# A change to a kernel

A Trainium2 kernel in Tile. Each change is traced through the code before it is run; then its result is given, and at the end why.

## The inputs

From the reference program:

~~~python
D_MODEL = 1024
BATCH = 1
SEQ = 1024
DEPTH = 1
DEC_BATCH = 1
DEC_SEQ = 64
PAST_LEN = 512
CHUNK = 64
Q_BLOCK = 128
EPS = 1e-6
MLA_HEADS = 4
Q_LORA = 384
KV_LORA = 256
QK_NOPE = 128
QK_ROPE = 64
QK_DIM = QK_NOPE + QK_ROPE
V_DIM = 128
ROPE_THETA = 10000.0
MLA_WIDTH = MLA_HEADS * V_DIM
GLA_HEADS = 4
GLA_DK = 64
GLA_DV = 128
GLA_GATE_RANK = 16
GLA_TAU = 16.0
GLA_WIDTH = GLA_HEADS * GLA_DV
MIX_WIDTH = MLA_WIDTH + GLA_WIDTH
IN_SPLITS = (Q_LORA, KV_LORA, QK_ROPE, GLA_HEADS * GLA_DK, GLA_HEADS * GLA_DK, GLA_WIDTH, GLA_GATE_RANK, GLA_WIDTH)
IN_COLS = Q_LORA + KV_LORA + QK_ROPE + 2 * GLA_HEADS * GLA_DK + GLA_WIDTH + GLA_GATE_RANK + GLA_WIDTH
D_FF = 4 * D_MODEL
kernel_name = 'hymba_mla_gla_adaln_stream_step'
_drawn_inputs = setup_inputs
def setup_inputs(seed: int = 0) -> dict:
    key = jax.random.key(seed)
    ks = jax.random.split(key, 28)
    def nrm(k, shape, s):
        return jax.random.normal(k, shape, jnp.float32) * s
    def gain(k, shape):
        return 1.0 + 0.02 * jax.random.normal(k, shape, jnp.float32)
    return {
        'x_prompt': nrm(ks[0], (BATCH, SEQ, D_MODEL), 1.0),
        'x_sample': nrm(ks[1], (DEC_BATCH, DEC_SEQ, D_MODEL), 1.0),
        'cache_mla_latent': nrm(ks[2], (DEPTH, DEC_BATCH, PAST_LEN, KV_LORA), 1.0),
        'cache_mla_krope': nrm(ks[3], (DEPTH, DEC_BATCH, PAST_LEN, QK_ROPE), 1.0),
        'state_gla': nrm(ks[4], (DEPTH, DEC_BATCH, GLA_HEADS, GLA_DK, GLA_DV), 1.0),
        'c_prompt': nrm(ks[5], (BATCH, D_MODEL), 1.0),
        'c_sample': nrm(ks[6], (DEC_BATCH, D_MODEL), 1.0),
        'w_ada': nrm(ks[7], (DEPTH, D_MODEL, 6 * D_MODEL), D_MODEL ** -0.5),
        'b_ada': nrm(ks[8], (DEPTH, 6 * D_MODEL), 0.02),
        'g_norm1': gain(ks[9], (DEPTH, D_MODEL)),
        'w_in': nrm(ks[10], (DEPTH, D_MODEL, IN_COLS), D_MODEL ** -0.5),
        'g_q_lora': gain(ks[11], (DEPTH, Q_LORA)),
        'w_uq': nrm(ks[12], (DEPTH, Q_LORA, MLA_HEADS * QK_DIM), Q_LORA ** -0.5),
        'g_kv_lora': gain(ks[13], (DEPTH, KV_LORA)),
        'w_ukv': nrm(ks[14], (DEPTH, KV_LORA, MLA_HEADS * (QK_NOPE + V_DIM)), KV_LORA ** -0.5),
        'g_q_head': gain(ks[15], (DEPTH, QK_DIM)),
        'g_k_head': gain(ks[16], (DEPTH, QK_DIM)),
        'w_gate_up': nrm(ks[17], (DEPTH, GLA_GATE_RANK, GLA_HEADS * GLA_DK), GLA_GATE_RANK ** -0.5),
        'b_gate_up': nrm(ks[18], (DEPTH, GLA_HEADS * GLA_DK), 0.1),
        'g_gla_out': gain(ks[19], (DEPTH, GLA_WIDTH)),
        'w_out': nrm(ks[20], (DEPTH, MIX_WIDTH, D_MODEL), MIX_WIDTH ** -0.5),
        'g_norm2': gain(ks[21], (DEPTH, D_MODEL)),
        'w_up': nrm(ks[22], (DEPTH, D_MODEL, D_FF), D_MODEL ** -0.5),
        'w_down': nrm(ks[23], (DEPTH, D_FF, D_MODEL), D_FF ** -0.5),
    }
def setup_inputs(seed=0):
    import zlib
    import numpy as np
    out = dict(_drawn_inputs(seed))
    spreads = {}
    factors = {'cache_mla_krope': 4.311,
     'g_norm1': 3.115,
     'g_q_lora': 24.199,
     'g_kv_lora': 7.148,
     'g_q_head': 25.071,
     'g_k_head': 23.158,
     'g_gla_out': 22.333,
     'g_norm2': 10.261}
    for name, (base, spread) in spreads.items():
        noise = np.random.default_rng([zlib.crc32(name.encode()), seed]).standard_normal(out[name].shape)
        drawn = base * np.exp(spread * noise) if base else spread * noise
        out[name] = __import__('jax').numpy.asarray(drawn.astype(out[name].dtype))
    for name, factor in factors.items():
        out[name] = (out[name] * factor).astype(out[name].dtype)
    return out
~~~

## The kernel

This version passes the check below. Parts that the changes do not touch are left out, as marked.

~~~python
from contextlib import ExitStack
import numpy as np
import concourse.bass as bass
import concourse.tile as tile
from concourse import mybir
from concourse.masks import make_identity
from concourse._compat import with_exitstack
F32 = mybir.dt.float32
F32R = mybir.dt.float32r
I32 = mybir.dt.int32
AF = mybir.ActivationFunctionType
ALU = mybir.AluOpType
AX = mybir.AxisListType
PSUM = bass.MemoryType.PSUM
DRAM = bass.MemoryType.DRAM
P = 128
D = 1024
KT = D // P
SEQ = 1024
DEC = 64
PAST = 512
TOK = SEQ + DEC
H = 4
FF = 4096
EPS = 1e-6
NEG = -3.0e38
TILES = [(i * P, P) for i in range(8)] + [(SEQ, DEC)]
HT = TOK // 2
CHUNKS = [(0, 384), (384, 384), (768, 320)]
SCALE = 192 ** -0.5
def f32(ap):
    return ap.bitcast(F32)
# ... lines 33 to 35 left out
def interleave(gens, rest=()):
    t = 0.0
    streams = [g if isinstance(g, Stream) else Stream(g) for g in gens]
    for s in streams:
        s.ready = 0.0
    while any(s not in rest for s in streams):
        able = [s for s in streams if s.cond is None or s.cond()]
        assert able, "streams wait for each other"
        ready = [s for s in able if s.ready <= t]
        if not ready:
            t = min(s.ready for s in able)
            continue
        s = ready[0]
        try:
            pe, wait, s.cond = next(s.gen)
            t += pe
            s.ready = t + wait
        except StopIteration:
            s.cond = None
            streams.remove(s)
@with_exitstack
def layer(ctx: ExitStack, tc: tile.TileContext, I, O):
    nc = tc.nc
    ACT, DVE, POOL, PE, SP = nc.scalar, nc.vector, nc.gpsimd, nc.tensor, nc.sync
    const = ctx.enter_context(tc.tile_pool(reuse_waits="tile", name="const", bufs=1))
    dram = ctx.enter_context(tc.tile_pool(name="dram", bufs=1, space=DRAM))
    psA = ctx.enter_context(tc.tile_pool(name="psA", bufs=4, space=PSUM))
    psT = ctx.enter_context(tc.tile_pool(name="psT", bufs=2, space=PSUM))
    psG = ctx.enter_context(tc.tile_pool(name="psG", bufs=2, space=PSUM))
    def mm_bank():
        return psA.tile([P, 512], F32, name="mm")
    def tp_bank():
        return psT.tile([P, 512], F32, name="tp")
    def g_bank():
        return psG.tile([P, 512], F32, name="g")
    def mm3(out, ah, al, bh, bl, first, last):
        PE.matmul(out, lhsT=ah, rhs=bh, start=first, stop=False)
        PE.matmul(out, lhsT=ah, rhs=bl, start=False, stop=False)
# ... lines 74 to 79 stand in the diff
                       ("g_q_lora", 3), ("g_kv_lora", 2), ("g_gla_out", 4)):
        ACT.dma_start(vs[row:row + rows], I[name].rearrange("a (r p) -> (a r) p", p=P))
        row += rows
    ACT.dma_start(vs[89:90], I["g_q_head"][:, 0:P])
    ACT.dma_start(vs[90:91], I["g_k_head"][:, 0:P])
    ident = const.tile([P, P], F32, name="ident")
    make_identity(nc, ident)
    mhalf = const.tile([P, 4], F32, name="mhalf")
    POOL.memset(mhalf, -0.5)
    scT = const.tile([P, KT, 32], F32, name="scT")
    POOL.memset(scT, 0.0)
    ones = const.tile([P, P], F32, name="ones")
    POOL.memset(ones, 1.0)
    def rstd(out, ss, n, w, inv, eps=EPS):
        POOL.tensor_scalar(out=out, in0=ss, scalar1=inv, scalar2=eps, op0=ALU.mult, op1=ALU.add)
        POOL.tensor_tensor(out=out, in0=out, in1=mhalf[:n, :w], op=ALU.pow)
    vT = const.tile([P, 91], F32, name="vT")
    pv = tp_bank()
    PE.transpose(pv[:, 0:91], vs, ident[:91, :91])
    DVE.tensor_copy(vT, pv[:, 0:91])
    cT, g1T, g2T, bT = vT[:, 0:16], vT[:, 16:24], vT[:, 24:32], vT[:, 32:80]
    gqlT, gkvT, gglT, gqhT, gkhT = vT[:, 80:83], vT[:, 83:85], vT[:, 85:89], vT[:, 89:90], vT[:, 90:91]
    ACT.activation(scT[:, :, 0:2], cT.rearrange("p (s k) -> p k s", s=2), AF.Silu)
    tc.keep_in_program_order(ACT.preload_act_table_set("natural_log_exp_and_others"))
    modT = const.tile([P, 6, KT, 2], F32, name="modT")
    G12 = const.tile([P, 2, KT, 2], F32, name="G12")
    kraw = const.tile([P, 13, 64], F32, name="kraw")
    mscq = const.tile([P, 9], F32, name="mscq")
    cq_d = dram.tile([P, 3, TOK], F32, name="cq_d")
    lat_d = dram.tile([P, 2, TOK], F32, name="lat_d")
# ... lines 110 to 117 stand in the diff
            was[k] = wpool.tile([P, D], F32, name=tag)
            SP.dma_start(was[k], I["w_ada"][k * P:(k + 1) * P, m * D:(m + 1) * D])
        for k in range(ahead):
            load(k)
        acc = None
        for k in range(KT):
            yield 0, 3500, None
            if acc is None:
                acc = bank()
            for j in range(4):
                PE.matmul(acc[32 * j:32 * j + 32, 0:256], lhsT=scT[:, k, :], rhs=was[k][:, 256 * j:256 * (j + 1)],
                          start=(k == 0), stop=(k == KT - 1), tile_position=(0, 32 * j))
            if k + ahead < KT:
                load(k + ahead)
# ... lines 132 to 140 stand in the diff
            PE.transpose(tp[:, hf * P:(hf + 1) * P], ms[:, hf * P:(hf + 1) * P], ident)
        src = tp[:, 0:256].rearrange("p (h j r) -> p j h r", h=2, r=32)[:, :, :, 0:2]
        bia = bT[:, 8 * m:8 * m + 8].rearrange("p (j h s) -> p j h s", h=2, s=1).broadcast_to([P, 4, 2, 2])
        DVE.tensor_tensor(out=modT[:, m].rearrange("p (j h) s -> p j h s", h=2), in0=src, in1=bia, op=ALU.add)
        if m in (1, 4):
            i, gT = (0, g1T) if m == 1 else (1, g2T)
            DVE.tensor_scalar(out=G12[:, i], in0=modT[:, m], scalar1=1.0, scalar2=None, op0=ALU.add)
            DVE.tensor_tensor(out=G12[:, i], in0=G12[:, i],
                              in1=gT.rearrange("p (k s) -> p k s", s=1).broadcast_to([P, KT, 2]), op=ALU.mult)
        yield 300, 0, None
    def normed_T(xt, xn, n, sm, put):
        st = sm.tile([P, 2], F32, name="st")
        ACT.activation(xn[:n], xt[:n], AF.Square, accum_out=st[:n, 0:1])
        rstd(st[:n, 1:2], st[:n, 0:1], n, 1, 1.0 / D)
        DVE.tensor_scalar(out=xn[:n], in0=xt[:n], scalar1=st[:n, 1:2], scalar2=None, op0=ALU.mult)
        yield 0, 3500, None
        for half in range(2):
            tp = tp_bank()
            for k in range(4):
                kt = 4 * half + k
                PE.transpose(tp[:, k * P:k * P + n], xn[:n, kt * P:(kt + 1) * P], ident[:n, :n])
            put(half, heads(tp)[:, :, :n])
            yield 450, 0, None
    wctx = ctx.enter_context(ExitStack())
    wp = wctx.enter_context(tc.tile_pool(reuse_waits="tile", name="wp", bufs=2, side="right"))
    rawp = wctx.enter_context(tc.tile_pool(reuse_waits="tile", name="rawp", bufs=3, side="right"))
    groups = {}
    def load_group(key, src, nk, n, step=2, after=None):
        if after is not None:
            yield 0, 0, after
        wh = wp.tile([P, nk, n], F32R, name="wh")
        wl = wp.tile([P, nk, n], F32R, name="wl")
        units = [(k, min(step, nk - k)) for k in range(0, nk, step)]
        raws = {}
        def load(u):
            k, kn = units[u]
            raws[u] = rawp.tile([P, kn, n], F32, name="raw")
            SP.dma_start(raws[u], src[k * P:(k + kn) * P].rearrange("(k p) n -> p k n", p=P))
        for u in range(min(3, len(units))):
            load(u)
        yield 0, 4000, None
        for u, (k, kn) in enumerate(units):
            ACT.copy(wh[:, k:k + kn], raws[u])
            DVE.tensor_tensor(out=wl[:, k:k + kn], in0=raws[u], in1=f32(wh[:, k:k + kn]), op=ALU.subtract)
            if u + 3 < len(units):
                load(u + 3)
            yield 0, 1500, None
        groups[key] = (wh, wl)
    done = set()
    def has(*keys):
        return lambda: all(k in done or k in groups for k in keys)
    hctx = ctx.enter_context(ExitStack())
    hpool = hctx.enter_context(tc.tile_pool(reuse_waits="tile", name="hpool", bufs=1, side="right"))
    hh = hpool.tile([P, KT, TOK], F32R, name="hh")
    hl = hpool.tile([P, KT, TOK], F32R, name="hl")
    with ExitStack() as dctx:
        wap = dctx.enter_context(tc.tile_pool(reuse_waits="tile", name="wap", bufs=5))
        xq = dctx.enter_context(tc.tile_pool(reuse_waits="tile", name="xq", bufs=2))
        sm = dctx.enter_context(tc.tile_pool(reuse_waits="tile", name="sm", bufs=3))
        hf = xq.tile([P, KT, TOK], F32, name="hf", bufs=1)
        def x_tiles():
            for i, (off, n) in enumerate(TILES):
                xt = xq.tile([P, D], F32, name="xt", bufs=3)
                SP.dma_start(xt[:n], I["x_sample"] if i == 8 else I["x_prompt"][off:off + n])
                xn = xq.tile([P, D], F32, name="xn")
                def put(half, src):
                    eng = ACT.copy if half else DVE.tensor_copy
                    eng(hf[:, 4 * half:4 * half + 4, off:off + n], src)
# ... lines 209 to 213 left out
        for (c0, cn) in CHUNKS:
            for kt in range(KT):
# ... lines 216 to 219 left out
                cs = slice(c0, c0 + cn)
# ... lines 221 to 224 left out
    def attn_pool(name, bufs):
        return actx.enter_context(tc.tile_pool(reuse_waits="tile", name=name, bufs=bufs))
# ... lines 227 to 229 left out
    with ExitStack() as gctx:
        big = gctx.enter_context(tc.tile_pool(reuse_waits="tile", name="big", bufs=1))
        gw = gctx.enter_context(tc.tile_pool(reuse_waits="tile", name="gw", bufs=2))
        sm = gctx.enter_context(tc.tile_pool(reuse_waits="tile", name="smg", bufs=2))
# ... lines 234 to 260 left out
        def loader():
            for j, (key, a, b) in enumerate(GROUPS):
                after = None if j < 2 else has("end " + GROUPS[j - 2][0])
                yield from load_group(key, w_in_cols(a, b), 8, b - a, after=after)
                if j in (1, 3, 5, 6):
                    yield from mod_vec({1: 2, 3: 3, 5: 4, 6: 5}[j], rawp, "raw", dp, mm_bank, 3)
            yield from load_group("UK", I["w_ukv"], 2, 1024, step=1, after=has("end Q1"))
            yield from load_group("UQ", I["w_uq"], 3, 768, step=1, after=has("end D1"))
        def columns(key, m, c0, cn):
            wh, wl = groups[key]
            ms = slice(P * m, P * m + P)
# ... lines 272 to 277 left out
        def rows(key, off, n, w):
            wh, wl = groups[key]
# ... lines 280 to 285 left out
        def main():
# ... lines 287 to 316 left out
                    a = gw.tile([P, 384], F32, name="sq")
# ... lines 318 to 337 left out
            def sums(g, c, cn, sq):
                pm = g_bank()
# ... lines 340 to 342 left out
                for j0, j1, n in ((0, 3, P),) if c < 2 else ((0, 2, P), (2, 3, DEC)):
                    dst = mscq[:n, 3 * c + j0:3 * c + j1]
# ... lines 345 to 348 left out
            for g, key in enumerate(("Q0", "Q0", "Q1")):
                yield 0, 0, has(key)
                for c, (c0, cn) in enumerate(CHUNKS):
                    ps = yield from columns(key, g % 2, c0, cn)
                    sq = gw.tile([P, 384], F32, name="sq")
# ... lines 354 to 398 left out
        def gla():
            rot = 0
            tail = None
            for i, (off, n) in enumerate(TILES):
# ... lines 403 to 436 left out
                be = sm.tile([P, 2], F32, name="be")
# ... lines 438 to 447 left out
                dg = sm.tile([P, 4], F32, name="dg")
# ... lines 449 to 457 left out
                for lv, hf in enumerate(halves):
# ... lines 459 to 479 left out
                    if lv == 2:
# ... lines 481 to 494 left out
                        if i >= 7:
                            dst = O["st_s"] if smp else O["st_p"]
# ... lines 497 to 519 left out
                def tail(off=off, n=n, og=og):
# ... lines 521 to 523 left out
                    mo = gw.tile([P, H, P], F32, name="mog", bufs=1)
# ... lines 525 to 531 left out
        weights, lats = Stream(loader()), Stream(latents())
        interleave([weights, gla(), main(), lats], rest=(weights, lats))
# ... lines 534 to 545 left out
        POOL.tensor_tensor(out=tab.rearrange("p t c d -> p (t c) d"), in0=tabk.rearrange("p t c d -> p (t c) d"),
                           in1=grow[:, w:w + 1].broadcast_to([P, 16, 64]), op=ALU.mult)
# ... lines 548 to 554 left out
    def get_T(pool, src, nb, off, n, tag):
        raw = pool.tile([P, nb, P], F32, name=tag, bufs=1)
# ... lines 557 to 562 left out
        POOL.tensor_tensor(out=cl[:, :, :n], in0=raw[:, :, :n], in1=f32(ch[:, :, :n]), op=ALU.subtract)
        return ch, cl
    def keys_values(lh, ll, ki, tab, n, kv, slot):
        ukh, ukl = groups["UK"]
        kn = kw.tile([P, H, P], F32, name="kn")
# ... lines 568 to 572 left out
        DVE.tensor_tensor(out=a[:n, 0], in0=kraw[:n, ki], in1=tabk[:n, tab, 0], op=ALU.mult)
        POOL.tensor_tensor(out=t_[:n, 0], in0=kraw[:n, ki], in1=tabk[:n, tab, 1], op=ALU.mult)
        DVE.tensor_tensor(out=R[:n, 0, :, 0:32], in0=a[:n, :, 0:32].broadcast_to([n, 2, 32]),
                          in1=t_[:n, :, 32:64].broadcast_to([n, 2, 32]), op=ALU.subtract)
        POOL.tensor_tensor(out=R[:n, 0, :, 32:64], in0=a[:n, :, 32:64].broadcast_to([n, 2, 32]),
                           in1=t_[:n, :, 0:32].broadcast_to([n, 2, 32]), op=ALU.add)
# ... lines 579 to 590 left out
        POOL.tensor_scalar(out=ss[:n, 0:4], in0=ss[:n, 0:4], scalar1=ss[:n, 8:9], scalar2=None, op0=ALU.add)
        rstd(ss[:n, 4:8], ss[:n, 0:4], n, 4, 1.0 / 192)
        rs = ss[:n, 4:8].rearrange("p (h o) -> p h o", o=1).broadcast_to([n, H, P])
        DVE.tensor_tensor(out=kn[:n], in0=kn[:n], in1=rs, op=ALU.mult)
        POOL.tensor_tensor(out=kr[:n], in0=R[:n].rearrange("p t d c -> p t (d c)").broadcast_to([n, H, P]),
                           in1=rs, op=ALU.mult)
        cs = slice(P * slot, P * slot + n)
        yield 0, 4500, None
        tp = heads(tp_bank())
# ... lines 600 to 602 left out
        DVE.scalar_tensor_tensor(out=kv.kl[:, :, cs], in0=tp[:, :, :n], scalar=gkhT, in1=f32(kv.kh[:, :, cs]),
                                 op0=ALU.mult, op1=ALU.subtract)
        yield 450, 800, None
        tp = heads(tp_bank())
# ... lines 607 to 609 left out
        DVE.tensor_tensor(out=kv.kr[64:P, :, cs], in0=tp[64:P, :, :n], in1=f32(kv.kr[64:P, :, cs]), op=ALU.subtract)
        yield 450, 0, None
    qts = {}
    def queries(i, ch, cl_, n, tab):
# ... lines 614 to 624 left out
        sq = qw.tile([P, 192], F32, name="qsq", bufs=1)
        for hd in range(H):
            ACT.activation(sq[:n], qn[:n, hd], AF.Square, accum_out=ss[:n, hd:hd + 1])
        POOL.tensor_scalar(out=ss[:n, 4:8], in0=ss[:n, 0:4], scalar1=192.0 / 192 ** 2, scalar2=epsq[:n, i:i + 1],
                           op0=ALU.mult, op1=ALU.add)
        POOL.tensor_tensor(out=ss[:n, 4:8], in0=ss[:n, 4:8], in1=mhalf[:n], op=ALU.pow)
        POOL.tensor_scalar(out=ss[:n, 0:4], in0=ss[:n, 4:8], scalar1=SCALE, scalar2=None, op0=ALU.mult)
        POOL.tensor_scalar(out=ss[:n, 4:8], in0=ss[:n, 4:8], scalar1=-SCALE, scalar2=None, op0=ALU.mult)
        a = qw.tile([P, H, 64], F32, name="qa", bufs=1)
        t_ = qw.tile([P, H, 64], F32, name="qt", bufs=1)
        cs = tabq[:n, tab:tab + 1, 0].broadcast_to([n, H, 64])
        sn = tabq[:n, tab:tab + 1, 1].broadcast_to([n, H, 64])
        POOL.tensor_tensor(out=a[:n], in0=qn[:n, :, P:192], in1=cs, op=ALU.mult)
        DVE.tensor_tensor(out=t_[:n], in0=qn[:n, :, P:192], in1=sn, op=ALU.mult)
# ... lines 639 to 646 left out
        tp = heads(tp_bank())
# ... lines 648 to 650 left out
        DVE.scalar_tensor_tensor(out=ql[:, :, :n], in0=tp[:, :, :n], scalar=gqhT, in1=f32(qh[:, :, :n]),
                                 op0=ALU.mult, op1=ALU.subtract)
        yield 450, 800, None
        tp = heads(tp_bank())
# ... lines 655 to 657 left out
        DVE.tensor_tensor(out=qrl[:, :, :n], in0=tp[:, :, :n], in1=f32(qrh[:, :, :n]), op=ALU.subtract)
# ... lines 659 to 661 left out
    def attend(i, hd, n, off, kvs, nkeys, masked):
        qh, ql, qrh, qrl, rq = qts[i]
        st = aw.tile([P, 8], F32, name="sta", bufs=4)
# ... lines 665 to 679 left out
        DVE.tensor_tensor(out=st[:n, 2:3], in0=st[:n, 0:1], in1=rq[:n, 4 + hd:5 + hd], op=ALU.mult)
# ... lines 681 to 694 left out
        def pv(args):
            pt, k0, kn_ = args
            for k in range(kn_):
                kt = k0 + k
# ... lines 699 to 701 left out
        for k0 in range(0, nkt, 4):
# ... lines 703 to 705 left out
            full = 0
# ... lines 707 to 722 left out
            mos[i] = aw.tile([P, H, P], F32, name="mo")
# ... lines 724 to 728 left out
    ORDER = [8] + list(range(8))
    def attended(i):
        return lambda: state["done"].get(i, 0) == H
    def past_keys():
        kvS.append(KV(kvA, 512))
        kvN.append(KV(kvA, 64))
        for t in range(4):
# ... lines 736 to 745 left out
            DVE.tensor_tensor(out=ll, in0=v, in1=f32(lh), op=ALU.subtract)
# ... lines 747 to 749 left out
    def new_keys(i):
        off, n = TILES[i]
        yield 0, 0, has(f"lat {i}")
# ... lines 753 to 760 left out
        done.add(f"k {i}")
    def keys_stream():
        for i in range(8):
            if i == 0:
                kvs.append(KV(kvB, 512))
            if i == 4:
                yield 0, 0, attended(8)
                kvs.append(KV(kvA, 512))
            yield from new_keys(i)
    def queries_stream():
        for w, i in enumerate(ORDER):
            off, n = TILES[i]
            yield 0, 0, has("UQ")
            craw = get_T(qw, cq_d, 3, off, n, "cqr")
            yield 0, 2500, None
            ch, cl_ = split_T(qw, craw, 3, n, "cq")
            yield 0, 1500, attended(ORDER[w - 2]) if w >= 2 else None
            yield from queries(i, ch, cl_, n, 4 if i == 8 else i)
            for hd in range(H):
                units.append((i, hd))
        done.add("proj end")
    def worker():
        while True:
            yield 0, 0, lambda: units or "proj end" in done
            if not units:
                return
            i, hd = units.pop(0)
            off, n = TILES[i]
            nch = 2 if i >= 4 else 1
            yield 0, 0, lambda: f"k {i}" in done and state["banks"] + nch <= 4
            state["banks"] += nch
            if i == 8:
                yield from attend(i, hd, n, off, [kvS[0], kvN[0]], PAST + DEC, False)
            else:
                yield from attend(i, hd, n, off, kvs, off + P, True)
# ... lines 796 to 805 stand in the diff
    DVE.tensor_scalar(out=epsq[:DEC, 8:9], in0=mscq[:DEC, 8:9], scalar1=EPS / 384.0, scalar2=EPS * EPS,
                      op0=ALU.mult, op1=ALU.add)
# ... lines 808 to 814 stand in the diff
    X = {ij: apool.tile([P, 4, HT], F32, name=f"x{ij}") for ij in (11, 12, 21, 22)}
    AH, AL = {}, {}
# ... lines 817 to 922 stand in the diff
        rr[0] += 1
        return (mm_bank, mm_bank, mm_bank, mm_bank, tp_bank, tp_bank, g_bank, g_bank)[rr[0] % 8]()
    with ExitStack() as uctx:
        ap_ = uctx.enter_context(tc.tile_pool(reuse_waits="tile", name="ap", bufs=1))
        for arr, j in ((AH, 6), (AH, 5), (AH, 2), (AL, 2), (AH, 3), (AH, 4), (AL, 3)):
            arr[j] = ap_.tile([P, 4, HT], F32R, name=f"{'ah' if arr is AH else 'al'}{j}")
        sq_ = uctx.enter_context(tc.tile_pool(reuse_waits="tile", name="sq", bufs=6))
        tq = uctx.enter_context(tc.tile_pool(reuse_waits="tile", name="tq", bufs=2))
        rawu = uctx.enter_context(tc.tile_pool(reuse_waits="tile", name="rawu", bufs=4))
        wq = uctx.enter_context(tc.tile_pool(reuse_waits="tile", name="wq", bufs=1))
        warr = {}
        def tokens():
            def part(j, x, k, cs, eng):
                split(AH[j][:, k, cs], AL[j][:, k, cs], x, eng)
            for cs in HALVES:
                for k in range(4):
                    t = tq.tile([P, 512], F32, name=f"t{1 + k % 2}")[:, 0:HT // 2]
                    sub(t, X[22][:, k, cs], X[11][:, k, cs], DVE)
                    part(2, t, k, cs, DVE)
                yield 0, 500, None
            done.add("tokens 2")
            yield 0, 500, has("rest 0")
            for j, x in ((3, 11), (4, 22), (5, 21), (6, 12)):
                for n, cs in enumerate(HALVES):
                    for k in range(4):
                        part(j, X[x][:, k, cs], k, cs, POOL if (k + n) % 2 else DVE)
                yield 0, 500, None
                done.add(f"tokens {j}")
                if j < 6:
                    AL[j + 1] = apool.tile([P, 4, HT], F32R, name=f"al{j + 1}", tag=f"x{x}")
# ... lines 953 to 955 left out
        slots = [(wq.tile([P, 4, P], F32R, name=f"wh{n}"), wq.tile([P, 4, P], F32R, name=f"wl{n}")) for n in range(8)]
        turn, held = [], {}
        def weights():
            raws = {}
            def put(j, src, eng):
                n = (turn[-1] + 1) % len(slots) if turn else 0
                turn.append(n)
                if n in held:
                    yield 0, 0, has(held[n])
                held[n] = f"p {j} {len(warr[j])}"
                split(*slots[n], src, eng)
                warr[j].append(slots[n])
            def first(j):
                for f in (j, j + 16):
                    t = rawu.tile([P, KT, P], F32, name="ru")
                    SP.dma_start(t, I["w_up"][:, f * P:(f + 1) * P].rearrange("(k p) n -> p k n", p=P))
# ... lines 972 to 1002 left out
        acc = {}
        def up():
            def product(j, i, h):
                yield 0, 0, lambda: len(warr.get(j, ())) > i and (i < 2 or f"tokens {i}" in done)
                wh, wl = warr[j][i]
                b, hs = bank()[:, 0:HT // 2], HALVES[h]
# ... lines 1009 to 1011 left out
                def st(n):
                    if (j, n) not in acc:
                        acc[j, n] = sq_.tile([P, HT], F32, name="st")
                    return acc[j, n]
                def add(out, a):
                    DVE.tensor_tensor(out=st(out)[:, hs], in0=st(a)[:, hs], in1=b, op=ALU.add)
# ... lines 1018 to 1057 left out
    with ExitStack() as dctx:
        PAIRS = (2, 2, 3, 3, 3, 3)
        SETS = 6
        def pool(name, bufs):
            return dctx.enter_context(tc.tile_pool(reuse_waits="tile", name=name, bufs=bufs))
        ep = pool("ep", 1)
        E = [ep.tile([P, 4, HT], F32, name=f"e{i}") for i in range(4)]
        rawd = [pool("rawd0", 4)]
# ... lines 1066 to 1068 left out
        tq = pool("tq2", 3)
        xp = pool("xp", 5)
# ... lines 1071 to 1073 left out
        raws = {}
        def load(j, h):
            w = rawd[h].tile([P, D], F32, name=f"rw{h}")
            SP.dma_start(w, I["w_down"][(j + 16 * h) * P:(j + 16 * h + 1) * P])
            u = rawd[h].tile([P, TOK], F32, name=f"ru{h}")
            SP.dma_start(u, u_d[j + 16 * h])
            raws[j, h] = (w, u)
        def operands():
# ... lines 1082 to 1084 left out
            def step(i, j):
# ... lines 1086 to 1115 left out
                wh, wl = wa_.tile([P, 512], F32R, name="wh"), wa_.tile([P, 512], F32R, name="wl")
# ... lines 1117 to 1122 left out
            for g, n in enumerate(PAIRS):
                for i in range(7):
                    for j in range(j0, j0 + n):
                        if len(order) >= SETS:
                            yield 0, 0, has("prod %d %d" % order[len(order) - SETS])
                        arrs.setdefault((g, i), []).append(step(i, j))
                        order.append((g, i))
                        if i in (3, 6) and j + 4 < 16:
                            load(j + 4, i // 6)
                        yield 0, 1500, None
                j0 += n
            done.add("operands")
        def down():
            for g in range(len(PAIRS)):
                for i in range(7):
                    for m in range(4):
                        yield from down_part(g, i, m)
                        if g == len(PAIRS) - 1:
                            finish(i, m)
                    done.add(f"prod {g} {i}")
        def down_part(g, i, m):
            ms = slice(m * P, m * P + P)
            for hs in HALVES:
                b = bank()[:, 0:HT // 2]
                for p in range(PAIRS[g]):
                    yield 0, 0, lambda: len(arrs.get((g, i), ())) > p
                    wh, wl, uh, ul = arrs[g, i][p]
                    mm3(b, wh[:, ms], wl[:, ms], uh[:, hs], ul[:, hs], p == 0, p == PAIRS[g] - 1)
                    yield 340, 0, None
                if g == 0:
                    ACT.copy(E[i][:, m, hs], b)
                else:
                    DVE.tensor_tensor(out=E[i][:, m, hs], in0=E[i][:, m, hs], in1=b, op=ALU.add)
        ready = []
        def finish(i, m):
            e1, e5, e6, e7, e4, e3, e2 = (e[:, m] for e in E)
            def add(o, a, eng):
                eng.tensor_tensor(out=o, in0=o, in1=a, op=ALU.add)
            if i == 0:
                add(e2, e1, DVE)
            elif i == 1:
                add(e3, e5, DVE)
            elif i == 2:
                add(e6, e1, DVE)
                add(e3, e6, DVE)
            elif i == 3:
                add(e7, e6, DVE)
                add(e4, e7, DVE)
                add(e5, e7, POOL)
                ready.append(e5)
            else:
                ready.append((e4, e3, e2)[i - 4])
# ... lines 1175 to 1195 stand in the diff
                load_x(r)
            yield 0, 0, has("operands")
# ... lines 1198 to 1228 stand in the diff
    ang = np.arange(SEQ, dtype=np.float32)[:, None] * inv[None, :]
    cos, sin = np.cos(ang).astype(np.float32), np.sin(ang).astype(np.float32)
    tab = np.concatenate([cos, cos, sin, sin], axis=1).reshape(8, P, P).transpose(1, 0, 2)
    masks = np.zeros((P, 7, 64), np.int32)
    s = np.arange(P)[:, None]
    t = np.arange(64)[None, :]
    for lv in range(7):
        hf = 64 >> lv
        masks[:, lv] = (s // (2 * hf) == t // hf) & (s % (2 * hf) < hf)
    ind = np.zeros((P, 2), np.float32)
    ind[:64, 0] = 1.0
# ... lines 1240 to 1246 stand in the diff
         ("st_s", (4, 64, 128), (1, 1, 4, 64, 128))]
_SHAPES = {"x_prompt": (SEQ, D), "x_sample": (DEC, D), "cache_mla_latent": (PAST, 256), "cache_mla_krope": (PAST, 64),
           "state_gla": (4, 64, 128), "w_ada": (D, 6 * D), "w_in": (D, 2256), "w_uq": (384, 768), "w_ukv": (256, 1024),
           "w_gate_up": (16, 256), "w_out": (D, D), "w_up": (D, FF), "w_down": (FF, D)}
def kernel(**inputs):
    import concourse.bacc as bacc
    from concourse.bass_utils import run_bass_kernel_spmd
    nc = bacc.Bacc("TRN2", target_bir_lowering=False, num_devices=1)
    arrays, I, O = {}, {}, {}
    data = {}
# ... lines 1257 to 1262 stand in the diff
        I[name] = nc.dram_tensor("in_" + name, a.shape, mybir.dt.from_np(a.dtype), kind="ExternalInput").ap()
    for name, shape, _ in _OUTS:
        O[name] = nc.dram_tensor("out_" + name, shape, F32, kind="ExternalOutput").ap()
    with tile.TileContext(nc, **TCKW) as tc:
# ... lines 1267 to 1270 stand in the diff
~~~

## The check

Each version is built for the chip and then run in the instruction-level simulator with its race detector on. The run must end, and the outputs must be finite and agree with the reference within bounds. A version can fail by a data race, a semaphore race, a deadlock, NaN or inf, wrong values, a read of memory that it has not written, or a refusal by the build. The simulator fills memory that was never written with NaN and refuses most reads of bytes that still belong to an earlier tile. Tile gives a tile its slot at its first write; tiles of one tag take their slots in the order in which the code first writes them, while other ready work may be reordered; a deadlock over slots is found when the kernel is built. The race detector takes semaphore waits and drains, with what follows from them, as order. Queue order serves between TensorE's matmuls and transposes, except in the row-tile case below; on another engine it does not order a compute instruction's write after an earlier compute instruction's read, whatever the distance. It also counts as data races, when nothing orders them, two engines on one PSUM bank and 32-partition quadrant, reads included; two matmuls from different row tiles of one tiling mode into one bank and quadrant; and two Pool instructions in which different Q7 cores both read or both write the same 16 partitions, the cores being counted from each operand's start partition. A wait on an engine's compute instruction covers its earlier compute instructions. Most reads of SBUF or PSUM bytes last written under another tensor's name are refused, padding included.

## Change 1, to the kernel above

~~~diff
--- before.py
+++ after.py
@@ -74,6 +74,11 @@
         PE.matmul(out, lhsT=al, rhs=bh, start=False, stop=last)
     def heads(ap):
         return ap.rearrange("p (h t) -> p h t", h=H)
+    def split(hi, lo, src, eng):
+        ACT.copy(hi, src)
+        eng.tensor_tensor(out=lo, in0=src, in1=f32(hi), op=ALU.subtract)
+    def sub(out, a, b, eng):
+        eng.tensor_tensor(out=out, in0=a, in1=b, op=ALU.subtract)
     vs = const.tile([91, P], F32, name="vs")
     row = 0
     for name, rows in (("c_prompt", 8), ("c_sample", 8), ("g_norm1", 8), ("g_norm2", 8), ("b_ada", 48),
@@ -110,8 +115,7 @@
     r_d = dram.tile([P, H, TOK], F32, name="r_d")
     mix_d = dram.tile([P, 8, TOK], F32, name="mix_d")
     u_d = dram.tile([32, P, TOK], F32, name="u_d")
-    x2_d = dram.tile([TOK, D], F32, name="x2_d")
-    gt_d = dram.tile([2, D], F32, name="gt_d")
+    x2_d = dram.tile([P, 8, TOK], F32, name="x2_d")
     def mod_vec(m, wpool, tag, mpool, bank, ahead):
         was = {}
         def load(k):
@@ -132,9 +136,6 @@
             yield 500, 0, None
         ms = mpool.tile([P, 256], F32, name="lat", bufs=2)
         ACT.copy(ms, acc[:, 0:256])
-        if m == 2:
-            for j in range(4):
-                SP.dma_start(gt_d[:, 256 * j:256 * j + 256], ms[32 * j:32 * j + 2])
         yield 0, 1000, None
         tp = tp_bank()
         for hf in range(2):
@@ -796,10 +797,34 @@
             state["done"][i] = state["done"].get(i, 0) + 1
             if state["done"][i] == H:
                 ACT.dma_start(mix_d[:, 0:4, off:off + n], mos[i][:, :, :n])
-    def wo_loader():
+    wo = []
+    def wo_place(m, k):
+        n = min((8 * m + k) // 20, 2)
+        return n, 8 * m + k - 20 * n
+    def wo_loader(blocks, new):
+        raws = {}
+        def load(m):
+            raws[m] = rawp.tile([P, KT, P], F32, name="raw")
+            SP.dma_start(raws[m], I["w_out"][:, m * P:(m + 1) * P].rearrange("(k p) n -> p k n", p=P))
+        for m in blocks[:3]:
+            load(m)
+        yield 0, 4000, None
+        for u, m in enumerate(blocks):
+            k = 0
+            while k < KT:
+                n, o = wo_place(m, k)
+                if n == len(wo):
+                    wo.append(new())
+                kn = min(KT, k + 20 - o) if n < 2 else KT
+                split(wo[n][0][:, o:o + kn - k], wo[n][1][:, o:o + kn - k], raws[m][:, k:kn], DVE)
+                k = kn
+            if u + 3 < len(blocks):
+                load(blocks[u + 3])
+            done.add(f"wo {m}")
+            yield 0, 1500, None
+    def wo_early():
         yield 0, 0, has("proj end")
-        yield from load_group("O0", I["w_out"][:, 0:320], 8, 320)
-        yield from load_group("O1", I["w_out"][:, 320:640], 8, 320)
+        yield from wo_loader(range(5), lambda: [wp.tile([P, 20, P], F32R, name=n) for n in ("wh", "wl")])
     interleave([weights, past_keys(), lats], rest=(weights,))
     hctx.close()
     DVE.tensor_scalar(out=epsq[:, 0:8], in0=mscq[:, 0:8], scalar1=EPS / 384.0, scalar2=EPS * EPS, op0=ALU.mult, op1=ALU.add)
@@ -808,7 +833,7 @@
     kvB = attn_pool("kvB", 1)
     qw = attn_pool("qw", 2)
     aw = attn_pool("aw", 2)
-    interleave([weights, wo_loader(), keys_stream(), queries_stream(), worker(), worker(), worker(), worker()])
+    interleave([weights, wo_early(), keys_stream(), queries_stream(), worker(), worker(), worker(), worker()])
     actx.close()
     apx = ctx.enter_context(ExitStack())
     apool = apx.enter_context(tc.tile_pool(reuse_waits="tile", name="apool", bufs=1))
@@ -817,106 +842,107 @@
     for j in range(2):
         AH[j] = apool.tile([P, 4, HT], F32R, name=f"ah{j}")
         AL[j] = apool.tile([P, 4, HT], F32R, name=f"al{j}")
-    def split(hi, lo, src, eng):
-        ACT.copy(hi, src)
-        eng.tensor_tensor(out=lo, in0=src, in1=f32(hi), op=ALU.subtract)
-    def sub(out, a, b, eng):
-        eng.tensor_tensor(out=out, in0=a, in1=b, op=ALU.subtract)
     T1, T2 = slice(0, HT), slice(HT, TOK)
     HALVES = (slice(0, HT // 2), slice(HT // 2, HT))
-    WORDER = (8, 0, 4, 1, 5, 2, 6, 3, 7)
+    HW = HT // 2
+    def place(c):
+        h, hs = divmod(c, 2)
+        if hs == 0:
+            return h, HALVES[0], ((0, 512 * h, HW, 0),)
+        return h, HALVES[1], ((0, 512 * h + HW, 512 - HW, 0), (1, SEQ + 32 * h, 32, 512 - HW))
     with ExitStack() as octx:
         ow = octx.enter_context(tc.tile_pool(reuse_waits="tile", name="ow", bufs=1))
-        gbc = ow.tile([P, 2, D], F32, name="gbc")
-        x2p = octx.enter_context(tc.tile_pool(reuse_waits="tile", name="x2p", bufs=2))
-        ow2 = octx.enter_context(tc.tile_pool(reuse_waits="tile", name="ow2", bufs=1))
-        woh = ow2.tile([P, KT, 384], F32R, name="woh")
-        wol = ow2.tile([P, KT, 384], F32R, name="wol")
         xw = octx.enter_context(tc.tile_pool(reuse_waits="tile", name="xw", bufs=2))
-        sm = octx.enter_context(tc.tile_pool(reuse_waits="tile", name="smo", bufs=3))
-        def loader():
-            for k in range(0, KT, 2):
-                raw = rawp.tile([P, 2, 384], F32, name="raw")
-                SP.dma_start(raw, I["w_out"][k * P:(k + 2) * P, 640:1024].rearrange("(k p) n -> p k n", p=P))
-                yield 0, 2500, None
-                ACT.copy(woh[:, k:k + 2], raw)
-                DVE.tensor_tensor(out=wol[:, k:k + 2], in0=raw, in1=f32(woh[:, k:k + 2]), op=ALU.subtract)
-            groups["O2"] = (woh, wol)
-        def gate_rows():
-            bbc = x2p.tile([P, D], F32, name="x2")
-            SP.dma_start(bbc, I["b_ada"][:, 2 * D:3 * D].broadcast_to([P, D]))
-            for s in range(2):
-                SP.dma_start(gbc[:, s], gt_d[s:s + 1].broadcast_to([P, D]))
-                POOL.tensor_tensor(out=gbc[:, s], in0=gbc[:, s], in1=bbc, op=ALU.add)
-        COLS = ((0, 320), (320, 320), (640, 384))
-        x2s = {}
+        WORDER = (0, 2, 1, 3)
+        sums = {}
+        def rows_of(c, k):
+            h, hs, _ = place(c)
+            return X[10 * (h + 1) + 1 + k // 4][:, k % 4, hs]
         def main():
             ld = {}
-            def load(i):
-                off, n = TILES[i]
-                xt = xw.tile([P, D], F32, name="xo")
-                mx = xw.tile([P, 8, P], F32, name="mx", bufs=1)
-                SP.dma_start(mx[:, :, :n], mix_d[:, :, off:off + n])
-                rr = xw.tile([P, H, P], F32, name="rr", bufs=1)
-                SP.dma_start(rr[:, :, :n], r_d[:, :, off:off + n])
-                SP.dma_start(xt[:n], I["x_sample"] if i == 8 else I["x_prompt"][off:off + n])
-                ld[i] = (xt, mx, rr)
-            load(WORDER[0])
-            gate_rows()
-            for w, i in enumerate(WORDER):
-                off, n = TILES[i]
-                s = int(i == 8)
-                xt, mx, rr = ld.pop(i)
-                ACT.activation(rr[:, :, :n], rr[:, :, :n], AF.Silu)
-                POOL.tensor_tensor(out=mx[:, 4:8, :n], in0=mx[:, 4:8, :n], in1=rr[:, :, :n], op=ALU.mult)
-                mh = xw.tile([P, 8, P], F32R, name="mh")
-                ml = xw.tile([P, 8, P], F32R, name="ml")
-                ACT.copy(mh[:, :, :n], mx[:, :, :n])
-                DVE.tensor_tensor(out=ml[:, :, :n], in0=mx[:, :, :n], in1=f32(mh[:, :, :n]), op=ALU.subtract)
-                if w + 1 < 9:
+            def load(c):
+                h, hs, parts = place(c)
+                mx = [xw.tile([P, 4, HW], F32, name="mx") for _ in range(2)]
+                rr = xw.tile([P, 4, HW], F32, name="rr", bufs=1)
+                for _, t0, n, o in parts:
+                    SP.dma_start(mx[0][:, :, o:o + n], mix_d[:, 0:4, t0:t0 + n])
+                    SP.dma_start(rr[:, :, o:o + n], r_d[:, :, t0:t0 + n])
+                    SP.dma_start(mx[1][:, :, o:o + n], mix_d[:, 4:8, t0:t0 + n])
+                for b in range(2):
+                    SP.dma_start(X[10 * (h + 1) + 1 + b][:, :, hs],
+                                 I["x_T"][512 * b:512 * b + 512, c * HW:(c + 1) * HW].rearrange("(k p) n -> p k n", p=P))
+                ld[c] = mx, rr
+            load(0)
+            for w, c in enumerate(WORDER):
+                _, _, parts = place(c)
+                mx, rr = ld.pop(c)
+                ACT.activation(rr, rr, AF.Silu)
+                mh = xw.tile([P, 8, HW], F32R, name="mh")
+                ml = xw.tile([P, 8, HW], F32R, name="ml")
+                split(mh[:, 0:4], ml[:, 0:4], mx[0], DVE)
+                POOL.tensor_tensor(out=mx[1], in0=mx[1], in1=rr, op=ALU.mult)
+                split(mh[:, 4:8], ml[:, 4:8], mx[1], DVE)
+                if w + 1 < 4:
                     load(WORDER[w + 1])
-                x2 = x2p.tile([P, D], F32, name="x2")
-                for g, (a, w) in enumerate(COLS):
-                    yield 0, 0, has(f"O{g}")
-                    wh, wl = groups[f"O{g}"]
-                    po = mm_bank()
+                acc = xw.tile([P, HW], F32, name="acc")
+                for m in range(8):
+                    yield 0, 0, has(f"wo {m}")
+                    po = mm_bank()[:, 0:HW]
                     for kt in range(KT):
-                        mm3(po[:n, :w], mh[:, kt, :n], ml[:, kt, :n], wh[:, kt, :w], wl[:, kt, :w], kt == 0, kt == KT - 1)
-                        yield 1.25 * w, 0, None
-                    DVE.tensor_tensor(out=x2[:n, a:a + w], in0=po[:n, :w], in1=gbc[:n, s, a:a + w], op=ALU.mult)
-                    POOL.tensor_tensor(out=x2[:n, a:a + w], in0=x2[:n, a:a + w], in1=xt[:n, a:a + w], op=ALU.add)
-                SP.dma_start(x2_d[off:off + n], x2[:n])
-                x2s[i] = (x2, xt)
-                done.add(f"x2 {i}")
+                        n, o = wo_place(m, kt)
+                        mm3(po, wo[n][0][:, o], wo[n][1][:, o], mh[:, kt], ml[:, kt], kt == 0, kt == KT - 1)
+                        yield 340, 0, None
+                    x2 = rows_of(c, m)
+                    for s, _, n, o in parts:
+                        DVE.scalar_tensor_tensor(out=x2[:, o:o + n], in0=po[:, o:o + n], scalar=modT[:, 2, m, s:s + 1],
+                                                 in1=x2[:, o:o + n], op0=ALU.mult, op1=ALU.add)
+                    SP.dma_start(x2_d[:, m, c * HW:(c + 1) * HW], x2)
+                    if m == 0:
+                        ACT.activation(acc, x2, AF.Square)
+                    else:
+                        sq = xw.tile([P, HW], F32, name="sq")
+                        ACT.activation(sq, x2, AF.Square)
+                        POOL.tensor_tensor(out=acc, in0=acc, in1=sq, op=ALU.add)
+                sums[c] = acc
+                done.add(f"x2 {c}")
         def norm2():
-            for i in WORDER:
-                off, n = TILES[i]
-                s = int(i == 8)
-                yield 0, 0, has(f"x2 {i}")
-                x2, xt = x2s.pop(i)
-                parts = ((10, 0, 32, 512), (20, 32, 64, 512)) if s else ((10 if i < 4 else 20, 0, P, P * (i % 4)),)
-                def put(half, src):
-                    for k in range(4):
-                        kt = 4 * half + k
-                        for row, a, b, c in parts:
-                            dst = X[row + 1 + half][:, k, c:c + b - a]
-                            if k % 2:
-                                ACT.activation(dst, src[:, k, a:b], AF.Identity, scale=G12[:, 1, kt, s:s + 1],
-                                               bias=modT[:, 3, kt, s:s + 1])
-                            else:
-                                DVE.tensor_scalar(out=dst, in0=src[:, k, a:b], scalar1=G12[:, 1, kt, s:s + 1],
-                                                  scalar2=modT[:, 3, kt, s:s + 1], op0=ALU.mult, op1=ALU.add)
-                yield from normed_T(x2, xt, n, sm, put)
-                cs = slice(512, HT) if s else slice(P * (i % 4), P * (i % 4) + P)
-                if s or i < 4:
-                    split(AH[0][:, :, cs], AL[0][:, :, cs], X[11][:, :, cs], POOL)
-                    split(AH[1][:, :, cs], AL[1][:, :, cs], X[12][:, :, cs], DVE)
-                if s or i >= 4:
-                    sub(X[11][:, :, cs], X[11][:, :, cs], X[21][:, :, cs], DVE)
-                    POOL.tensor_tensor(out=X[21][:, :, cs], in0=X[21][:, :, cs], in1=X[22][:, :, cs], op=ALU.add)
-                    sub(X[12][:, :, cs], X[12][:, :, cs], X[22][:, :, cs], POOL)
-                    DVE.tensor_tensor(out=X[12][:, :, cs], in0=X[12][:, :, cs], in1=X[11][:, :, cs], op=ALU.add)
-        interleave([loader(), norm2(), main()])
+            for c in WORDER:
+                h, hs, parts = place(c)
+                yield 0, 0, has(f"x2 {c}")
+                acc = sums.pop(c)
+                blocks = ((0, P), (P, P), (2 * P, HW - 2 * P))
+                pm = tp_bank()
+                for j, (o, n) in enumerate(blocks):
+                    PE.matmul(pm[:n, j:j + 1], lhsT=acc[:, o:o + n], rhs=ones[:, 0:1], start=True, stop=True)
+                st = xw.tile([P, 3], F32, name="st")
+                for a, b, n in ((0, 2, P), (2, 3, blocks[2][1])):
+                    DVE.tensor_scalar(out=st[:n, a:b], in0=pm[:n, a:b], scalar1=1.0 / D, scalar2=EPS, op0=ALU.mult, op1=ALU.add)
+                    POOL.tensor_tensor(out=st[:n, a:b], in0=st[:n, a:b], in1=mhalf[:n, 0:b - a], op=ALU.pow)
+                dg = xw.tile([P, 3, P], F32, name="dg", bufs=1)
+                for j, (o, n) in enumerate(blocks):
+                    DVE.tensor_scalar(out=dg[:n, j, :n], in0=ident[:n, :n], scalar1=st[:n, j:j + 1], scalar2=None, op0=ALU.mult)
+                yield 0, 3000, None
+                bc = tp_bank()
+                for j, (o, n) in enumerate(blocks):
+                    PE.matmul(bc[:, o:o + n], lhsT=ones[:n, :], rhs=dg[:n, j, :n], start=True, stop=True)
+                yield 600, 0, None
+                for k in range(8):
+                    x = rows_of(c, k)
+                    for s, _, n, o in parts:
+                        xs = x[:, o:o + n]
+                        DVE.scalar_tensor_tensor(out=xs, in0=xs, scalar=G12[:, 1, k, s:s + 1], in1=bc[:, o:o + n],
+                                                 op0=ALU.mult, op1=ALU.mult)
+                        ACT.activation(xs, xs, AF.Identity, bias=modT[:, 3, k, s:s + 1])
+                if h == 0:
+                    split(AH[0][:, :, hs], AL[0][:, :, hs], X[11][:, :, hs], POOL)
+                    split(AH[1][:, :, hs], AL[1][:, :, hs], X[12][:, :, hs], DVE)
+                else:
+                    sub(X[11][:, :, hs], X[11][:, :, hs], X[21][:, :, hs], DVE)
+                    POOL.tensor_tensor(out=X[21][:, :, hs], in0=X[21][:, :, hs], in1=X[22][:, :, hs], op=ALU.add)
+                    sub(X[12][:, :, hs], X[12][:, :, hs], X[22][:, :, hs], POOL)
+                    DVE.tensor_tensor(out=X[12][:, :, hs], in0=X[12][:, :, hs], in1=X[11][:, :, hs], op=ALU.add)
+        late = wo_loader(range(5, 8), lambda: [ow.tile([P, 24, P], F32R, name=n) for n in ("woh", "wol")])
+        interleave([late, norm2(), main()])
     wctx.close()
     rr = [0]
     def bank():
@@ -1175,21 +1201,15 @@
         ROWS = tuple((int(r // 4 < 2), r % 4 + 4 * (r // 4 in (0, 2))) for r in range(16))
         ld = {}
         XT = 5 * [None] + ["rw0", "ru0", "rw1", "ru1"] + 3 * ["rw0", "ru0"] + [None]
-        def rows_of(dram_p, dram_s, th, cs):
-            return (dram_p[512 * th:512 * th + 512, cs].rearrange("(t p) c -> p t c", p=P),
-                    dram_s[32 * th:32 * th + 32, cs])
         def load_x(r):
             th, mo = ROWS[r]
-            cs, tag = slice(P * mo, P * mo + P), XT[r]
+            tag = XT[r]
             if tag is None:
-                xr = xp.tile([P, 5 * P], F32, name="xr")
+                xr = xp.tile([P, HT], F32, name="xr")
             else:
-                xr = rawd[int(tag[2])].tile([P, TOK if tag[1] == "u" else D], F32, name=tag)[:, 0:5 * P]
-            xr = xr.rearrange("p (t c) -> p t c", c=P)
-            p_, s_ = rows_of(x2_d, x2_d[SEQ:TOK], th, cs)
-            SP.dma_start(xr[:, 0:4], p_)
-            SP.dma_start(xr[0:32, 4], s_)
-            ld[r] = xr, cs
+                xr = rawd[int(tag[2])].tile([P, TOK if tag[1] == "u" else D], F32, name=tag)[:, 0:HT]
+            SP.dma_start(xr, x2_d[:, mo, HT * th:HT * th + HT])
+            ld[r] = xr
         def x2_loads():
             yield 0, 0, lambda: (len(PAIRS) - 1, 0) in arrs
             for r in range(9):
@@ -1198,31 +1218,19 @@
             for r in range(9, 15):
                 load_x(r)
             done.add("x2 loads")
-        def outputs(w):
+        def outputs():
             yield 0, 0, has("x2 loads")
-            for r in range(w, 16, 2):
+            for r in range(16):
                 yield 0, 500, lambda: len(ready) > r
                 c, (th, mo) = ready[r], ROWS[r]
-                xr, cs = ld.pop(r)
-                yt = tq.tile([P, HT], F32, name="tu")
-                ACT.activation(yt[:, 0:512], c[:, 0:512], AF.Copy, scale=modT[:, 5, mo, 0:1])
-                ACT.activation(yt[:, 512:HT], c[:, 512:HT], AF.Copy, scale=modT[:, 5, mo, 1:2])
-                yield 0, 1500, None
-                tp = bank()
-                for t in range(4):
-                    PE.transpose(tp[:, P * t:P * t + P], yt[:, P * t:P * t + P], ident)
-                DVE.tensor_tensor(out=xr[:, 0:4], in0=tp.rearrange("p (t c) -> p t c", c=P), in1=xr[:, 0:4], op=ALU.add)
-                yield 450, 0, None
-                tp = bank()
-                PE.transpose(tp[0:32, 0:P], yt[:, 512:HT], ident)
-                DVE.tensor_tensor(out=xr[0:32, 4], in0=tp[0:32, 0:P], in1=xr[0:32, 4], op=ALU.add)
-                p_, s_ = rows_of(O["y_p"], O["y_s"], th, cs)
-                SP.dma_start(p_, xr[:, 0:4])
-                SP.dma_start(s_, xr[0:32, 4])
-                yield 110, 0, None
+                xr = ld.pop(r)
+                for s, a, b in ((0, 0, 512), (1, 512, HT)):
+                    DVE.scalar_tensor_tensor(out=xr[:, a:b], in0=c[:, a:b], scalar=modT[:, 5, mo, s:s + 1], in1=xr[:, a:b],
+                                             op0=ALU.mult, op1=ALU.add)
+                SP.dma_start(O["y_T"][mo * P:(mo + 1) * P, HT * th:HT * th + HT], xr)
                 if r == 2:
                     load_x(15)
-        interleave([operands(), x2_loads(), outputs(0), outputs(1), down()])
+        interleave([operands(), x2_loads(), outputs(), down()])
 def _tables():
     half = 32
     inv = np.power(np.float32(10000.0), -np.arange(half, dtype=np.float32) / np.float32(half)).astype(np.float32)
@@ -1240,7 +1248,8 @@
     ind[64:, 1] = 1.0
     return {"k_rope_tab": np.ascontiguousarray(tab), "gla_masks": masks, "gla_ind": ind}
 TCKW = {}
-_OUTS = [("y_p", (SEQ, D), (1, SEQ, D)), ("y_s", (DEC, D), (1, DEC, D)),
+ORDER = np.r_[0:512, SEQ:SEQ + 32, 512:SEQ, SEQ + 32:TOK]
+_OUTS = [("y_T", (D, TOK), None),
          ("lat_p", (SEQ, 256), (1, 1, SEQ, 256)), ("kr_p", (SEQ, 64), (1, 1, SEQ, 64)),
          ("st_p", (4, 64, 128), (1, 1, 4, 64, 128)),
          ("lat_s", (DEC, 256), (1, 1, DEC, 256)), ("kr_s", (DEC, 64), (1, 1, DEC, 64)),
@@ -1257,6 +1266,7 @@
     for name, a in inputs.items():
         a = np.asarray(a)
         data[name] = np.ascontiguousarray(a.reshape(_SHAPES.get(name, (1, a.size))))
+    data["x_T"] = np.ascontiguousarray(np.concatenate([data["x_prompt"], data["x_sample"]])[ORDER].T)
     data.update(_tables())
     for name, a in data.items():
         arrays["in_" + name] = a
@@ -1267,4 +1277,7 @@
         layer(tc, I, O)
     r = run_bass_kernel_spmd(nc, [arrays], core_ids=[0])
     got = r.results[0]
-    return tuple(np.asarray(got["out_" + name]).reshape(full) for name, _, full in _OUTS)
+    y = np.empty((TOK, D), np.float32)
+    y[ORDER] = np.asarray(got["out_y_T"]).T
+    return (y[:SEQ].reshape(1, SEQ, D), y[SEQ:].reshape(1, DEC, D),
+            *(np.asarray(got["out_" + name]).reshape(full) for name, _, full in _OUTS[1:]))
~~~

### Trace

1. The diff, hunk by hunk.
   - `split`/`sub` move up.
   - `x2_d` becomes `[P, 8, TOK]`, and `gt_d` and its DMA go.
   - `wo_loader`/`wo_place` pack `w_out` blocks into tags `wh`/`wl` of `wp` and `woh`/`wol` of `ow`, through `raw`.
   - The out-projection is feature-major: `xw` tags `mx`, `rr`, `mh`, `ml`, `acc`, `sq`, `st`, `dg`; PSUM `mm` and `tp`; direct DMA into `X`.
   - `norm2` uses matmul sums.
   - `load_x`/`outputs` lose their transposes.
   - `x_T` is a new input and `y_T` a new output, both permuted by `ORDER`.

2. Removed gate path. Only the deleted `gbc` code read `gt_d`. The new gate is `modT[:, 2, m, s:s + 1]`. `mod_vec` writes `modT[:, m]` with the `bT` bias for every m, 2 included, and the loader calls it with 2. The bias is present and the writer precedes.

3. Token order. HT=544, HW=272.
   - `place(0)`: prompt 0..271.
   - `place(1)`: prompt 272..511 at columns 0..239, samples 0..31 at 240..271.
   - `place(2)`: prompt 512..783.
   - `place(3)`: prompt 784..1023, then samples 32..63.

   `ORDER` is 0:512, 1024:1056, 512:1024, 1056:1088, so `x_T` columns `c*HW:(c+1)*HW` are exactly these tokens. The host inverse `y[ORDER] = ....T` matches. The `ORDER` inside `layer` is a separate local.

4. Weight packing, by hand.
   - m=0: n=0, o=0, kn=8.
   - m=1: o=8.
   - m=2: o=16, kn=min(8, 0+20-16)=4 fills slots 16..19; then k=4 gives n=1, o=0, `len(wo)`=1 makes the second pair, kn=8 fills 0..3.
   - m=3: o=4..11. m=4: o=12..19.
   - m=5: 40 gives n=2, o=0, and the late call makes the 24-slot pair. m=7: o=16..23.

   `main` reads with the same `wo_place`, after `has(f"wo {m}")`. Each 128-column block holds `w_out[k*128+p, m*128+col]`, so `lhsT` is K by output feature. Every slot read is written.

5. Could slots of `wp` deadlock? Tags `wh`/`wl` have two slots, with UK and UQ before. `wo_early` waits for "proj end", after all UQ uses, so the first pair can take UQ's slot. The second then needs UK's, whose last readers are keys 6 and 7, possibly traced later. Those readers need neither `wo[1]` nor the `raw` slots that block 2 holds, and other ready work may pass. No cycle arises. The pair is 20*128*4 = 10240 B per tile, the same as the former `[P, 8, 320]`. `raw` is 4096 B, as `[P, D]` was.

6. Space in the octx phase. Old: 8192 + 8192 + 24576 + 8192 + 4096 + 2048 + 16384 = 71680 B plus `st`. New: `woh`/`wol` 24576, `mx` 8704, `rr` 4352, `mh`/`ml` 34816, `acc`/`sq` 4352, `dg` 1536, so 78336 plus `st`. Growth is 6656 B. Around it, `apool` is 8*8704 = 69632; `wp` with a 10240 B maximum is 40960; `rawp` is 12288. Together that is about 201.2 KB of about 212,800 B, leaving about 11.6 KB for `const`, whose printed tiles come to about 7 KB. `GROUPS` and some constants are left out, so the total cannot be closed. Nothing printed overflows, but a small risk remains.

7. Loads in `main`. `mx` has two slots and each chunk takes both. `load(WORDER[w + 1])` is traced after the splits of the current chunk, so the next first writes wait only on earlier reads. `rr` with one slot is freed by the Pool multiply before that. For c=1 the parts cover 0..239 and 240..271, so all 272 columns are filled before `split` reads. The X DMA writes the chunk's own slice `hs`, disjoint from others.

8. Projection. `mm3(po, wo hi, wo lo, mh[:, kt], ml[:, kt])` gives 128 features by 272 tokens, 1088 B, within one 2 KiB bank; `first` is kt==0. The operands are F32R made by `ACT.copy` and the DVE subtract. The evacuation has one PSUM input, `po`, with `x2` in SBUF, which the Trainium skill's PSUM page allows (at most one PSUM tensor for VectorE). `x2` was loaded with x, so the result is x + gate*po.

9. Is `x2` altered before its DMA to `x2_d` or its Square has read it? `norm2` writes it in place later; Tile tracks the write after those reads and adds the semaphore. `acc` has two slots: chunk 1's (the third) waits for the sum matmuls of chunk 0, traced promptly after "x2 0". No cycle.

10. `norm2` sums. Blocks are (0,128), (128,128), (256,16). `pm[:n, j:j+1]` uses fp32 `acc` against `ones[:, 0:1]`. Each has `start=True` in one bank. The skill's PSUM page says first_mm clears bits, not data, and none of these accumulates, so the other columns survive. `st` is computed on [128, 0:2] and [16, 2:3], exactly the cells written; no NaN cell is read.

11. Broadcast. `dg[:n, j, :n]` is ident times `st`, and `ones[:n, :]` against it yields the row of rstd on 128 partitions, columns 0..271 of `bc`. The last block has K=16 from partition 0 and the others K=128. Could this count as different row tiles? Both start at row 0 and the sizes are not one tiling mode with two rows, and they write disjoint columns; queue order serves. The DVE reads of `bc` are held by Tile's bank tracking.

12. Modulation: DVE multiplies by `G12[:, 1, k, s]` and `bc`, then ACT adds `modT[:, 3]`. For c=0, `AH`/`AL` are taken from X11/X12 before c=2 rewrites that half; likewise c=1 before c=3. `WORDER` = (0,2,1,3) guarantees it. Each h==1 pass reads an h==0 half already normalized.

13. Pool operands. The new Pool work uses SBUF only: `mx`, `rr`, `acc`, `sq`, `st`, `mhalf`, `X`, `AH[0]`, `AL[0]`. All start at partition 0, so cores keep their own partitions. No PSUM operand reaches Pool.

14. Output. `load_x` reads `x2_d[:, mo, HT*th:HT*th+HT]`, chunks 2*th and 2*th+1, all eight m written. `xr` is [P, 544], carved from wider `rw`/`ru` tiles where tagged. XT has 5+4+6+1 = 16 entries. Row 15's `xr` is the sixth on five slots and is requested at r==2, after row 0's use. The gates split at 512, the sample boundary. `y_T` receives every (th, mo) of `ROWS` once.

15. Forecast: no fault found. The riskiest new access is the straddling weight block m=2, closed by `kn = min(KT, k + 20 - o)` and the shared `wo_place`. The remaining doubt is the space total of step 6, which the omitted lines decide. The version is expected to pass.

Verdict before the run: it passes the check (chance of passing: 83 in 100).

### Result

The version passed the check.

## Why change 1 passed

A near version deadlocked:

~~~text
DeadlockException: Deadlock detected!
Tile woh_7006 (needed by I-7008, InstTensorCopy from kernel.py::78) is waiting for a slot of tag 'woh' (without tag= or offset=, a tile's tag is its name) of pool 'ow' (bufs=1); all of that tag's slots are held by woh_6962.
Tile mh_7467 (needed by I-7469, InstTensorCopy from kernel.py::78) is waiting for a slot of tag 'mh' (without tag= or offset=, a tile's tag is its name) of pool 'xw' (bufs=2); all of that tag's slots are held by mh_6905, mh_7172.
[cut]
~~~

From that version to this one:

~~~diff
--- before.py
+++ after.py
@@ -799,4 +799,7 @@
                 ACT.dma_start(mix_d[:, 0:4, off:off + n], mos[i][:, :, :n])
     wo = []
+    def wo_place(m, k):
+        n = min((8 * m + k) // 20, 2)
+        return n, 8 * m + k - 20 * n
     def wo_loader(blocks, new):
         raws = {}
@@ -810,8 +813,8 @@
             k = 0
             while k < KT:
-                n, o = divmod(8 * m + k, 20)
+                n, o = wo_place(m, k)
                 if n == len(wo):
                     wo.append(new())
-                kn = min(KT, k + 20 - o)
+                kn = min(KT, k + 20 - o) if n < 2 else KT
                 split(wo[n][0][:, o:o + kn - k], wo[n][1][:, o:o + kn - k], raws[m][:, k:kn], DVE)
                 k = kn
@@ -887,5 +890,5 @@
                     po = mm_bank()[:, 0:HW]
                     for kt in range(KT):
-                        n, o = divmod(8 * m + kt, 20)
+                        n, o = wo_place(m, kt)
                         mm3(po, wo[n][0][:, o], wo[n][1][:, o], mh[:, kt], ml[:, kt], kt == 0, kt == KT - 1)
                         yield 340, 0, None
~~~

The place most easily broken is the last weight pair. `ow` has `bufs=1`, so tags `woh` and `wol` have one slot each, and all four chunks in `WORDER` read that pair for m=5, 6 and 7.

In this version `wo_place` caps n at 2. Block 7 therefore gets n=2, o=16, and `if n < 2 else KT` makes kn=8. The block fills slots 16..23 of the 24-slot tile, and `len(wo)` stays 3.

The near version used `divmod(8 * m + k, 20)`. Block 7 was cut at kn=4, then k=4 gave divmod(60, 20) = (3, 0), so `new()` ran again for a second `woh`. Chunk 0's m=7 products (kt 4..7) needed that second pair. The first pair could be freed only after chunk 3's products.

The message shows this: `woh_7006` waits on the slot held by `woh_6962`. The line `mh_7467` is likely the third chunk's tile, waiting on `mh_6905` and `mh_7172`, which the stuck products still have to read.

The deciding rule, which the message fits: a tag has `bufs` slots, and a slot is freed only when all accesses to its tile, here the reads by the products, are done. The build stopped, so the near version gave no program.

On a chip. No chip run of this version is shown, and a pass in the simulator leaves that open.

The trace in hindsight. Step 4 decided it: "the late call makes the 24-slot pair. m=7: o=16..23" is the count that keeps one `woh`. It did not add that `ow` has one slot per tag, nor that every chunk rereads the pair. Step 15 ranked block m=2 as riskiest and quoted `kn = min(KT, k + 20 - o)` without `if n < 2 else KT`, the part that matters for m=7.

Recounted: 78336 + 69632 + 40960 + 12288 = 201216 B, leaving about 11,600 of about 212,800. Step 6 rested on left-out `GROUPS` and constants; the pass settles that space suffices. Step 5's slot question and step 11's row-tile doubt are settled for this check.

To carry over. When blocks are packed across tiles of a pool with `bufs=1`, run the packing to the last block and count the tiles created per tag. One tile too many deadlocks if the first is still read by later chunks that wait on the second.
